# A change to a kernel

A Trainium2 kernel in Tile. Each change is traced through the code before it is run; then its result is given, and at the end why.

## The inputs

From the reference program:

~~~python
D_MODEL = 1024
BATCH = 1
SEQ = 1024
DEPTH = 1
MIX_WIDTH = D_MODEL
POOL_WIDTH = MIX_WIDTH // 2
POOL_WINDOWS = (2, 4, 8, 16)
N_POOL_GROUPS = len(POOL_WINDOWS)
POOL_GROUP_DIM = POOL_WIDTH // N_POOL_GROUPS
ATTN_WIDTH = MIX_WIDTH - POOL_WIDTH
HEAD_DIM = 64
N_ATTN_HEADS = ATTN_WIDTH // HEAD_DIM
DILATED_BRANCHES = ((128, 1), (512, 4), (2048, 16))
ATTN_BLOCK = 128
IN_WIDTH = POOL_WIDTH + 3 * ATTN_WIDTH
N_REL_BUCKETS = 32
REL_MAX_EXACT = N_REL_BUCKETS // 2
REL_MAX_DISTANCE = 2048
N_EXPERTS = 32
TOP_K = 4
D_EXPERT = D_MODEL
SWIGLU_LIMIT = 7.0
SWIGLU_ALPHA = 1.702
MOE_BLOCK = 128
PLE_DIM = 256
NORM_EPS = 1e-6
NEG_INF = -1e30
kernel_name = "hybrid_pool_dilated_attn_moe_ple"
_drawn_inputs = setup_inputs
def setup_inputs(seed: int = 0) -> dict:
    key = jax.random.key(seed)
    ks = jax.random.split(key, 24)
    f32 = jnp.float32
    nrm = lambda k, shape, s: jax.random.normal(k, shape, f32) * s
    gain = lambda k, shape: 1.0 + 0.05 * jax.random.normal(k, shape, f32)
    return {
        "x": nrm(ks[0], (BATCH, SEQ, D_MODEL), 1.0),
        "p": nrm(ks[1], (DEPTH, BATCH, SEQ, PLE_DIM), 1.0),
        "g_mix": gain(ks[2], (DEPTH, D_MODEL)),
        "w_in": nrm(ks[3], (DEPTH, D_MODEL, IN_WIDTH), D_MODEL ** -0.5),
        "w_pool": nrm(ks[4], (DEPTH, N_POOL_GROUPS, POOL_GROUP_DIM, POOL_GROUP_DIM), POOL_GROUP_DIM ** -0.5),
        "pool_scale": gain(ks[5], (DEPTH, POOL_WIDTH)),
        "rel_bias": nrm(ks[6], (N_REL_BUCKETS, N_ATTN_HEADS), 0.5),
        "w_out": nrm(ks[7], (DEPTH, MIX_WIDTH, D_MODEL), MIX_WIDTH ** -0.5),
        "g_ffn": gain(ks[8], (DEPTH, D_MODEL)),
        "w_router": nrm(ks[9], (DEPTH, D_MODEL, N_EXPERTS), D_MODEL ** -0.5),
        "b_router": nrm(ks[10], (DEPTH, N_EXPERTS), 0.01),
        "w_gate_up": nrm(ks[11], (DEPTH, N_EXPERTS, D_MODEL, 2 * D_EXPERT), D_MODEL ** -0.5),
        "b_gate_up": nrm(ks[12], (DEPTH, N_EXPERTS, 2 * D_EXPERT), 0.01),
        "w_down": nrm(ks[13], (DEPTH, N_EXPERTS, D_EXPERT, D_MODEL), D_EXPERT ** -0.5),
        "b_down": nrm(ks[14], (DEPTH, N_EXPERTS, D_MODEL), 0.01),
        "g_ple": gain(ks[15], (DEPTH, D_MODEL)),
        "w_ple_gate": nrm(ks[16], (DEPTH, D_MODEL, D_MODEL), D_MODEL ** -0.5),
        "w_ple_proj": nrm(ks[17], (DEPTH, PLE_DIM, D_MODEL), PLE_DIM ** -0.5),
        "g_final": gain(ks[18], (D_MODEL,)),
    }
def setup_inputs(seed=0):
    import zlib
    import numpy as np
    out = dict(_drawn_inputs(seed))
    spreads = {}
    factors = {'b_gate_up': 8.0, 'b_down': 8.0, 'g_ple': 7.58}
    for name, (base, spread) in spreads.items():
        noise = np.random.default_rng([zlib.crc32(name.encode()), seed]).standard_normal(out[name].shape)
        drawn = base * np.exp(spread * noise) if base else spread * noise
        out[name] = __import__('jax').numpy.asarray(drawn.astype(out[name].dtype))
    for name, factor in factors.items():
        out[name] = (out[name] * factor).astype(out[name].dtype)
    return out
~~~

## The kernel

This version passes the check below. Parts that the changes do not touch are left out, as marked.

~~~python
import math
from contextlib import ExitStack
import numpy as np
import concourse.bass as bass
import concourse.tile as tile
from concourse import mybir
from concourse.bass import ds
from concourse._compat import with_exitstack
F32 = mybir.dt.float32
F32R = mybir.dt.float32r
BF = mybir.dt.bfloat16
I32 = mybir.dt.int32
U32 = mybir.dt.uint32
AF = mybir.ActivationFunctionType
OP = mybir.AluOpType
AX = mybir.AxisListType
PSUM = bass.MemoryType.PSUM
DRAM = bass.MemoryType.DRAM
D = 1024
T = 1024
NT = T // 128
NK = D // 128
NH = 8
NE = 32
NBUCKET = 32
RLEN = 1152
BIG = 1e30
N_MORE = 18
ROOM = 160
def processing_order():
    more, less = list(range(N_MORE)), list(range(N_MORE, NE))
    return [(more if (s + 1) * N_MORE // NE > s * N_MORE // NE else less).pop(0) for s in range(NE)]
RANK = processing_order()
REM = [int(r < N_MORE) for r in RANK]
# ... lines 35 to 46 left out
    add = np.full((1, RLEN), BIG, np.float32)
    add[0, ok] = -np.log(mult[ok].astype(np.float64)).astype(np.float32)
    return onehot, add
def row_bc(ap_1d, n, parts=128):
    return bass.AP(tensor=ap_1d.tensor, offset=ap_1d.offset, ap=[[0, parts], [1, n]])
@with_exitstack
def layer(ctx, tc, x, p, g_mix, w_in, w_pool, pool_scale, rel_bias, w_out, g_ffn, w_router,
# ... lines 54 to 61 left out
    consts = ctx.enter_context(tc.tile_pool(name="consts", bufs=1, side="left"))
    dr = ctx.enter_context(tc.tile_pool(name="dr", bufs=1, space=DRAM))
    ctx.enter_context(tc.manual_schedule())
    ident = consts.tile([128, 128], F32, name="ident")
    def differences(pl):
        io = pl.tile([128, 128], I32, name="io")
        pool.iota(io, pattern=[[1, 128]], base=0, channel_multiplier=-1)
        return io
    iota32 = consts.tile([128, NE], F32, name="iota32")
    pool.iota(iota32, pattern=[[1, NE]], base=0, channel_multiplier=0, allow_small_or_imprecise_dtypes=True)
    def mm3(ps, wh, wl, xh, xl, start, stop):
        pe.matmul(ps, wh, xh, start=start, stop=False)
        pe.matmul(ps, wh, xl, start=False, stop=False)
        pe.matmul(ps, wl, xh, start=False, stop=stop)
    def split(hi, lo, src):
        act.activation(hi, src, AF.Copy)
        dve.tensor_tensor(lo, src, hi.bitcast(F32), OP.subtract)
    def rstd_of(pl, ss):
        v = pl.tile([128, 1], F32, name="rv", bufs=3)
        dve.tensor_scalar(v, ss, 1.0 / D, 1e-6, op0=OP.mult, op1=OP.add)
        s = pl.tile([128, 1], F32, name="rs", bufs=3)
        act.activation(s, v, AF.Sqrt)
        r = pl.tile([128, 1], F32, name="rr", bufs=3)
        dve.reciprocal(r, s)
        a = pl.tile([128, 1], F32, name="ra", bufs=3)
        dve.scalar_tensor_tensor(a, r, v, r, op0=OP.mult, op1=OP.mult)
        dve.tensor_scalar(a, a, -0.5, 1.5, op0=OP.mult, op1=OP.add)
        dve.tensor_tensor(r, r, a, OP.mult)
        return r
    mixa_p = tc.tile_pool(name="mixa", bufs=1, side="left")
    mixa = mixa_p.__enter__()
    mixA = mixa.tile([128, 4, T], F32, name="mixA")
    v_p = tc.tile_pool(name="vp", bufs=1, side="right")
    vp = v_p.__enter__()
    v = vp.tile([128, NT, 512], F32, name="v")
    h_p = tc.tile_pool(name="hp", bufs=1, side="right")
    hp = h_p.__enter__()
    hh = hp.tile([128, NK, T], F32R, name="hh")
    hl = hp.tile([128, NK, T], F32R, name="hl")
    stg_p = tc.tile_pool(name="stg", bufs=1, side="right")
    stg = stg_p.__enter__()
    qk_p0 = tc.tile_pool(name="qk0", bufs=1, side="left")
    qk0 = qk_p0.__enter__()
    xp_p = tc.tile_pool(name="xp", bufs=1, side="left")
    xp = xp_p.__enter__()
    psA_p = tc.tile_pool(name="psA", bufs=1, space=PSUM)
# ... lines 108 to 110 left out
    def load_x(i):
        xt[i] = xp.tile([128, D], F32, name="xt", bufs=2)
        sp.dma_start(xt[i], x[i * 128:(i + 1) * 128, :])
    load_x(0)
    gmix = xp.tile([128, D], F32, name="gmix")
# ... lines 116 to 118 left out
    def load_w(key, src, shape):
        raw[key] = stg.tile([128, 1024], F32, name="wr", bufs=min(3, nstg))
        sp.dma_start(raw[key].rearrange("p (k c) -> p k c", k=shape[0]), src)
    def split_w(key, shape):
        h = stg.tile([128, 1024], F32R, name="wh", bufs=nstg)
        l = stg.tile([128, 1024], F32R, name="wl", bufs=nstg)
        split(h, l, raw.pop(key))
        wh[key] = h.rearrange("p (k c) -> p k c", k=shape[0])
        wl[key] = l.rearrange("p (k c) -> p k c", k=shape[0])
    VS, CS = (2, 512), (8, 128)
    nstg = 4
    def load_v(c):
        load_w(("v", c), win_v[:, 2 * c:2 * c + 2, 1536:2048], VS)
    def load_c(c):
        load_w(c, win_v[:, :, c * 128:(c + 1) * 128], CS)
# ... lines 134 to 137 left out
    def prep(i):
        sq = xp.tile([128, D], F32, name="y", bufs=2)
        ss = xp.tile([128, 1], F32, name="ss", bufs=2)
        act.activation(sq, xt[i], AF.Square, accum_out=ss)
        r = rstd_of(xp, ss)
        dve.scalar_tensor_tensor(sq, xt[i], r, gmix, op0=OP.mult, op1=OP.mult)
        return sq
    def transposes(y, i, bs):
        for b in bs:
            t = psA.tile([128, 4, 128], F32, name="t", bufs=3)
            for k in range(4):
                pe.transpose(t[:, k, :], y[:, (4 * b + k) * 128:(4 * b + k + 1) * 128], ident)
            s = (slice(None), slice(4 * b, 4 * b + 4), slice(i * 128, (i + 1) * 128))
            act.activation(hh[s], t, AF.Copy)
            dve.tensor_tensor(hl[s], t, hh[s].bitcast(F32), OP.subtract)
# ... lines 153 to 155 left out
    def v_gemm(i):
        ps = psA.tile([128, 512], F32, name="z", bufs=4)
        for k in range(NK):
            if i and k >= 6 and i + 1 < NT:
                transposes(ys[i + 1], i + 1, [k - 6])
            key = ("v", k // 2)
            s = (slice(None), k, slice(i * 128, (i + 1) * 128))
            mm3(ps, hh[s], hl[s], wh[key][:, k % 2, :], wl[key][:, k % 2, :], k == 0, k == NK - 1)
        act.activation(v[:, i, :], ps, AF.Copy)
    for i in range(NT):
# ... lines 166 to 176 left out
        if i == 4:
            m = qk0.tile([128, 5, T], F32R, name="qk0")
# ... lines 179 to 184 left out
    stg_p = tc.tile_pool(name="stg2", bufs=1, side="right", reuse_waits="tile")
# ... lines 186 to 189 left out
    up_p = tc.tile_pool(name="up", bufs=1, side="left")
    up = up_p.__enter__()
    cnt = up.tile([128, 16], F32, name="cnt")
    rc = up.tile([128, 16], F32, name="rc")
    pool.iota(cnt, pattern=[[1, 16]], base=1, channel_multiplier=0, allow_small_or_imprecise_dtypes=True)
    dve.reciprocal(rc, cnt)
    wpl = up.tile([128, 4, 128], F32, name="wpl")
    act.dma_start(wpl, w_pool[0].rearrange("g c d -> c g d"))
    psc = up.tile([128, 4], F32, name="psc")
    act.dma_start(psc, pool_scale[0].rearrange("(g d) -> d g", d=128), allow_slow_non_contiguous=True)
    oh = up.tile([NBUCKET, RLEN], F32, name="oh")
    act.dma_start(oh, onehot)
    rb = up.tile([NBUCKET, NH], F32, name="rb")
    act.dma_start(rb, rel_bias)
    am = up.tile([NH, RLEN], F32, name="am")
    act.dma_start(am, row_bc(addm, RLEN, NH))
    rvec = dr.tile([NH, RLEN], F32, name="rvec")
    rrep = dr.tile([NH, 128, RLEN], F32, name="rrep")
    def relative_bias():
        rvs = up.tile([NH, RLEN], F32, name="rvs")
        for c in range(3):
            s = slice(c * 384, (c + 1) * 384)
            ps = psA.tile([NH, 384], F32, name="z", bufs=4)
            pe.matmul(ps, rb, oh[:, s], start=True, stop=True)
            dve.tensor_tensor(rvs[:, s], ps, am[:, s], OP.add)
        act.dma_start(rvec, rvs)
        for h in range(NH):
            act.dma_start(rrep[h],
                          bass.AP(tensor=rvec.tensor, offset=rvec.offset + h * RLEN, ap=[[0, 128], [1, RLEN]]))
    ut = [up.tile([128, 16 + T], F32, name=f"ut{n}", bufs=1) for n in range(4)]
# ... lines 220 to 222 left out
    def z_gemm(c, evac, w=512):
        for n in range(T // w):
            ps = psA.tile([128, 512], F32, name="z", bufs=4)[:, :w]
            s = slice(n * w, n * w + w)
            for k in range(NK):
                mm3(ps, wh[c][:, k, :], wl[c][:, k, :], hh[:, k, s], hl[:, k, s], k == 0, k == NK - 1)
            evac(ps, s)
    def u_evac(g):
        def f(ps, s):
            act.activation(ut[g % 2][:, 16 + s.start:16 + s.stop], ps, AF.Copy)
        return f
    def window(g):
# ... lines 235 to 242 left out
        pl = up.tile([128, T], F32, name="pl", bufs=2)
        tmp = up.tile([128, 16], F32, name="tmp", bufs=2)
# ... lines 245 to 248 left out
    def pool_map(g):
        for half in range(2):
            s = slice(half * 512, half * 512 + 512)
            ps = psA.tile([128, 512], F32, name="z", bufs=4)
            pe.matmul(ps, wpl[:, g, :], pooled[g][:, s], start=True, stop=True)
            act.activation(mixA[:, g, s], ps, AF.Copy, scale=psc[:, g:g + 1])
    QK = {}
    def qk_evac(c):
        pr = c % 4
        if pr not in QK:
            t = (qk.tile([128, 5, T], F32R, name="qk", bufs=3) if pr else qk0.tile([128, 5, T], F32R, name="qk0"))
# ... lines 260 to 277 left out
    for n in range(12):
        if n == 6:
            up_p.__exit__(None, None, None)
            qk_p = tc.tile_pool(name="qk", bufs=1, side="left")
# ... lines 282 to 296 left out
    mixb_p = tc.tile_pool(name="mixb", bufs=1, side="left", reuse_waits="tile")
    mixb = mixb_p.__enter__()
    mixB = mixb.tile([128, 4, T], F32, name="mixB")
    at_p = tc.tile_pool(name="at", bufs=1, side="right", reuse_waits="tile")
    at = at_p.__enter__()
    psB_p = tc.tile_pool(name="psB", bufs=1, space=PSUM, reuse_waits="tile")
    psB = psB_p.__enter__()
    tb = {}
    def load_tb(pr):
        tb[pr] = at.tile([128, 2, T], F32, name="tb", bufs=2)
        for s in range(2):
            sp.dma_start(tb[pr][:, s, :],
                         bass.AP(tensor=rrep.tensor, offset=rrep.offset + (2 * pr + s) * 128 * RLEN + 127,
                                 ap=[[RLEN - 1, 128], [1, T]]))
    SE, LS, ET, PV = {}, {}, {}, {}
    UNIT = [2, 3, 6, 7, 0, 1, 4, 5]
    def qk_unit(u, s):
# ... lines 314 to 317 left out
        ps = psB.tile([128, T], F32, name=f"S{s}")
# ... lines 319 to 324 left out
        if i % 2 == 0 and s == 0:
            LS[u // 2] = at.tile([128, 2, 2], F32, name="ls", bufs=3)
        se = at.tile([128, T], F32, name="se", bufs=NSE)
        mn = at.tile([128, 1], F32, name="mn", bufs=4)
# ... lines 329 to 333 left out
    def t_unit(u, s):
        pr, i = u // 8, UNIT[u % 8]
        if i % 2 == 0:
            ET[u // 2, s] = at.tile([128, 8, 256], F32, name="et", bufs=4)
        se = SE.pop((u, s))
        for j0 in range(0, i + 1, 4):
            j1 = min(i + 1, j0 + 4)
            t = psB.tile([128, 4, 128], F32, name="t", bufs=3)
            for j in range(j0, j1):
                pe.transpose(t[:, j - j0, :], se[:, j * 128:(j + 1) * 128], ident)
            dst = ET[u // 2, s][:, j0:j1, (i % 2) * 128:(i % 2) * 128 + 128]
            act.activation(dst, t[:, :j1 - j0, :], AF.Copy)
        if i % 2 and s:
            dve.reciprocal(LS[u // 2], LS[u // 2])
            lb = at.tile([128, 2, 2, 64], F32, name="lb", bufs=2)
            dve.tensor_copy(lb, LS[u // 2][:, :, :, None].to_broadcast([128, 2, 2, 64]))
            LS[u // 2] = lb
    def pv(w, part):
        pr, ii = w // 4, UNIT[2 * (w % 4)] // 2
        last = 2 * ii + 1
        if part == 0:
            PV[w] = psB.tile([128, 256], F32, name="o", bufs=1)
        o = PV[w]
        for j in range(part * (ii + 1), (part + 1) * (ii + 1)):
            c0 = 128 if j == last else 0
            for s in range(2):
                h = 2 * pr + s
                pe.matmul(o[64 * s:64 * s + 64, c0:], v[:, j, h * 64:(h + 1) * 64],
                          ET[w, s][:, j, c0:], start=(j == 0), stop=(j == last))
        if part == 0:
            return
        t = psB.tile([128, 4, 128], F32, name="t", bufs=3)
        for a in range(2):
            pe.transpose(t[:, a, :], LS[w][:, a].rearrange("p s d -> p (s d)"), ident)
        rl = at.tile([128, 256], F32, name="rl", bufs=1)
        act.activation(rl.rearrange("p (a q) -> p a q", a=2), t[:, :2, :], AF.Copy)
        dve.tensor_tensor(mixB[:, pr, ii * 256:ii * 256 + 256], o, rl, OP.mult)
    wo = {}
    wo_raw = {}
    def load_wo(k):
        wo_raw[k] = at.tile([128, D], F32, name="wor", bufs=NWO)
        sp.dma_start(wo_raw[k], w_out[k * 128:(k + 1) * 128, :])
    def split_wo(k):
        if k % 2 == 0:
            wo[k // 2] = (qk.tile([128, 5, T], F32R, name="qk", bufs=3) if k else
                          qk0.tile([128, 5, T], F32R, name="qk0"))
        t = wo[k // 2]
        split(t[:, 2 * (k % 2)], t[:, 2 * (k % 2) + 1], wo_raw.pop(k))
    SPLIT_AT = {10: 0, 13: 1, 17: 2, 20: 3, 25: 4, 28: 5, 32: 6, 33: 7}
    NSE, NWO, LAG = 5, 1, 2
# ... lines 384 to 405 left out
    rt_p = tc.tile_pool(name="rt", bufs=1, side="right", reuse_waits="tile")
    rt = rt_p.__enter__()
    f3_p = tc.tile_pool(name="f3", bufs=1, side="right", reuse_waits="tile")
    f3 = f3_p.__enter__()
    psC_p = tc.tile_pool(name="psC", bufs=1, space=PSUM, reuse_waits="tile")
    psC = psC_p.__enter__()
    acc = dr.tile([T + ROOM, D], F32, name="acc")
    h2d = dr.tile([T + ROOM, D], F32, name="h2d")
    gates = rt.tile([128, NT, NE], F32, name="gates")
    msk = f3.tile([128, NT, NE], BF, name="msk")
    pc = psC.tile([128, NE], F32, name="pk", bufs=1)
    xr, ms, X1, Y2, RS, XT, LP, GS = {}, {}, {}, {}, {}, {}, {}, {}
    def prep_tile(i):
        xr[i] = f3.tile([128, D], F32, name="xr", bufs=2)
        sp.dma_start(xr[i], x[i * 128:(i + 1) * 128, :])
        h = f3.tile([128, NK, 128], F32R, name="mh", bufs=2)
        l = f3.tile([128, NK, 128], F32R, name="ml", bufs=2)
        for n, m in ((0, mixA), (1, mixB)):
            split(h[:, 4 * n:4 * n + 4, :], l[:, 4 * n:4 * n + 4, :], m[:, :, i * 128:(i + 1) * 128])
        ms[i] = (h, l)
    def out_gemm(i):
        fill = {(1, 4): [(turn_x1, i, 0)]}
        if i:
            fill.update({(0, 2): [(turn_x1, i - 1, 1)], (0, 5): [(logits, i - 1)], (1, 0): [(pick, i - 1)],
                         (1, 6): [(count, i - 1)] + [(turn_mask, 0)] * (i == 5)})
        if i > 1:
            fill.update({(0, 6): [(gate, i - 2)], (1, 2): [(turn_gates, i - 2)], (1, 7): [(down_bias, i - 2)]})
        if i in (1, 3, 5):
            fill[1, 1] = [(bias_parts, i // 2)] + [(bias_loads, i // 2 + 1)] * (i < 5)
        h, l = ms.pop(i)
        X1[i] = f3.tile([128, D], F32, name="x1", bufs=3)
        Y2[i] = f3.tile([128, D], F32, name="y2", bufs=2)
        ss = f3.tile([128, 2], F32, name="ss2", bufs=2)
        for b in range(2):
            ps = psC.tile([128, 512], F32, name=f"x{b}", bufs=2)
            c = slice(512 * b, 512 * b + 512)
            for k in range(NK):
                for f, *args in fill.get((b, k), ()):
                    f(*args)
                t = wo[k // 2]
                mm3(ps, h[:, k, :], l[:, k, :], t[:, 2 * (k % 2), c], t[:, 2 * (k % 2) + 1, c], k == 0, k == NK - 1)
            dve.tensor_tensor(X1[i][:, c], ps, xr[i][:, c], OP.add)
            act.activation(Y2[i][:, c], X1[i][:, c], AF.Square, accum_out=ss[:, b:b + 1])
        dve.tensor_tensor(ss[:, 0:1], ss[:, 0:1], ss[:, 1:2], OP.add)
        RS[i] = rstd_of(f3, ss[:, 0:1])
    def h2_out(i):
        dve.scalar_tensor_tensor(Y2[i], X1[i], RS[i], gffn, op0=OP.mult, op1=OP.mult)
        sp.dma_start(h2d[i * 128:(i + 1) * 128, :], Y2[i])
    def turn_x1(i, b):
        if b == 0:
            XT[i] = f3.tile([128, NK, 128], F32, name="xT", bufs=2)
        t = psC.tile([128, 4, 128], F32, name="t", bufs=2)
        for k in range(4):
            pe.transpose(t[:, k, :], X1[i][:, (4 * b + k) * 128:(4 * b + k + 1) * 128], ident)
        act.activation(XT[i][:, 4 * b:4 * b + 4, :], t, AF.Copy)
    def logits(i):
        lp = psC.tile([NE, 128], F32, name="lp", bufs=1)
        for k in range(NK):
            pe.matmul(lp, wrt[:, k, :], XT[i][:, k, :], start=(k == 0), stop=(k == NK - 1))
        LP[i] = f3.tile([NE, 128], F32, name="lps", bufs=2)
        act.activation(LP[i], lp, AF.Copy)
    def pick(i):
        t = psC.tile([128, 4, 128], F32, name="t", bufs=2)
        pe.transpose(t[:, 0, :NE], LP[i], ident[:NE, :NE])
        lg = f3.tile([128, NE], F32, name="lg", bufs=2)
        dve.scalar_tensor_tensor(lg, t[:, 0, :NE], RS[i], brt, op0=OP.mult, op1=OP.add)
        m8 = f3.tile([128, 8], F32, name="m8", bufs=2)
        dve.max(m8, lg)
        i8 = f3.tile([128, 8], U32, name="i8", bufs=2)
        dve.max_index(i8, m8, lg)
        f8 = f3.tile([128, 4], F32, name="f8", bufs=2)
        dve.tensor_copy(f8, i8[:, :4])
        top = f3.tile([128, 1], F32, name="top", bufs=2)
        dve.tensor_scalar(top, m8[:, 0:1], -1.0, None, op0=OP.mult)
        e4 = f3.tile([128, 4], F32, name="e4", bufs=2)
        es = f3.tile([128, 1], F32, name="es", bufs=2)
        act.activation(e4, m8[:, :4], AF.Exp, bias=top, accum_out=es)
        eq = f3.tile([128, 4, NE], F32, name="eq", bufs=2)
        dve.tensor_tensor(eq, iota32[:, None, :].to_broadcast([128, 4, NE]),
                          f8[:, :, None].to_broadcast([128, 4, NE]), OP.is_equal)
        with nc.allow_low_precision(reason="zeros and ones"):
            dve.tensor_reduce(msk[:, i, :], eq.rearrange("p k e -> p e k"), axis=AX.X, op=OP.add)
        GS[i] = (eq, e4, es)
    def gate(i):
        eq, e4, es = GS[i]
        dve.reciprocal(es, es)
        dve.tensor_tensor(eq, eq, e4[:, :, None].to_broadcast([128, 4, NE]), OP.mult)
        dve.tensor_reduce(gates[:, i, :], eq.rearrange("p k e -> p e k"), axis=AX.X, op=OP.add)
        dve.tensor_scalar(gates[:, i, :], gates[:, i, :], es, None, op0=OP.mult)
    def turn_gates(i):
        t = psC.tile([128, 4, 128], F32, name="t", bufs=2)
        pe.transpose(t[:NE, 0, :], gates[:, i, :], ident)
        GS[i] = f3.tile([96, 128], F32R, name="gs", bufs=2)
        act.activation(GS[i][:NE], t[:NE, 0, :], AF.Copy)
        act.activation(GS[i][2 * NE:], t[:NE, 0, :], AF.Copy)
        dve.tensor_tensor(GS[i][NE:2 * NE], t[:NE, 0, :], GS[i][:NE].bitcast(F32), OP.subtract)
    def down_bias(i):
        g = GS.pop(i)
        for b in range(2):
            c = slice(512 * b, 512 * b + 512)
            t = psC.tile([128, 4, 128], F32, name="t", bufs=2).rearrange("p a b -> p (a b)")
            pe.matmul(t, g, bdn[:, c], start=True, stop=True)
            dve.tensor_tensor(X1[i][:, c], X1[i][:, c], t, OP.add)
        sp.dma_start(acc[i * 128:(i + 1) * 128, :], X1[i])
    def count(i):
        pe.matmul(pc, ones, msk[:, i, :], start=(i == 0), stop=(i == NT - 1))
    def turn_mask(b):
        t = psC.tile([128, 4, 128], F32, name="t", bufs=2)
        pe.matmul(t[:, 0, :], msk[:, 4 * b:4 * b + 4, :].rearrange("p i e -> p (i e)"), identb, start=True, stop=True)
        act.activation(mskT[:, b, :], t[:, 0, :], AF.Copy)
    prep_tile(0)
    prep_tile(1)
    gffn = f3.tile([128, D], F32, name="gffn")
    sp.dma_start(gffn, row_bc(g_ffn, D))
    wrt = f3.tile([128, NK, NE], F32, name="wrt")
    sp.dma_start(wrt, w_router.rearrange("(k p) e -> p k e", p=128))
    gcol = f3.tile([128, NK], F32, name="gcol")
    sp.dma_start(gcol, g_ffn[0].rearrange("(k p) -> p k", p=128), allow_slow_non_contiguous=True)
    brt = f3.tile([128, NE], F32, name="brt")
    sp.dma_start(brt, row_bc(b_router, NE))
# ... lines 526 to 528 left out
    zero = f3.tile([128, D], F32, name="x1", bufs=3)[:ROOM // 2]
    pool.memset(zero, 0.0)
    for t in (acc, h2d):
        for a in range(2):
            act.dma_start(t[T + a * (ROOM // 2):T + (a + 1) * (ROOM // 2), :], zero)
    tri = rt.tile([128, 128], BF, name="tri")
    dve.tensor_scalar(tri, differences(f3), 0.0, None, op0=OP.is_gt)
    ones = rt.tile([128, 128], BF, name="ones")
    dve.memset(ones, 1.0)
    identb = f3.tile([128, 128], BF, name="identb")
    dve.tensor_copy(identb, ident)
    mskT = f3.tile([128, 2, 128], BF, name="mskT")
    pcol = rt.tile([128, 1], F32, name="pcol")
    pool.iota(pcol, pattern=[[0, 1]], base=0, channel_multiplier=1, allow_small_or_imprecise_dtypes=True)
    rank_row = f3.tile([128, NE], F32, name="rank_row")
    base = rt.tile([128, NE], F32, name="base")
    for s in range(NE):
        pool.memset(rank_row[:, s:s + 1], float(RANK[s]))
        pool.memset(base[:, s:s + 1], float(128 + 32 * REM[s]))
    rrow = f3.tile([128, NE], F32, name="rrow")
    dve.tensor_scalar(rrow, iota32, -1.0, 31.0, op0=OP.mult, op1=OP.add)
    rcol = f3.tile([NE, 1], F32, name="rcol")
    dve.tensor_scalar(rcol, pcol[:NE], -1.0, 31.0, op0=OP.mult, op1=OP.add)
    slots = rt.tile([128, 256], BF, name="slots")
    pool.iota(slots[:, :128], pattern=[[1, 128]], base=1, channel_multiplier=0,
              allow_small_or_imprecise_dtypes=True)
    pool.iota(slots[:, 128:], pattern=[[0, 4], [1, 32]], base=129, channel_multiplier=0,
              allow_small_or_imprecise_dtypes=True)
    spare = rt.tile([128, 1], F32, name="spare")
    dve.tensor_scalar(spare, pcol, float(T), None, op0=OP.add)
    quart = rt.tile([128, 1], F32, name="quart")
    sparer = rt.tile([128, 1], F32, name="sparer")
    bt = f3.tile([128, 1], I32, name="bt")
    pool.iota(bt, pattern=[[0, 1]], base=0, channel_multiplier=1)
    qi = f3.tile([128, 1], I32, name="qi")
    dve.tensor_scalar(qi, bt, 5, None, op0=OP.arith_shift_right)
    dve.tensor_copy(quart, qi)
    p31 = f3.tile([128, 1], F32, name="p31")
# ... lines 567 to 569 left out
    own = f3.tile([128, NE], F32, name="own")
    dve.tensor_scalar(own, iota32, p31, None, op0=OP.is_equal)
    maskq = f3.tile([128, 4], F32, name="maskq")
    dve.tensor_scalar(maskq, iota32[:, :4], quart, None, op0=OP.is_equal)
    c7 = rt.tile([128, 1], F32, name="c7")
    aux = rt.tile([128, NT, NE, 6], BF, name="aux")
    for i in range(NT):
        pool.memset(aux[:, i, :, 0], float(128 * i))
    pool.memset(aux[:, :, :, 2], 1.0)
    with nc.allow_low_precision(reason="exact parts"):
        dve.tensor_copy(aux[:, :, :, 1], pcol[:, :, None].to_broadcast([128, NT, NE]))
    bgu = rt.tile([96, 2 * D], BF, name="bgu")
    bdn = f3.tile([96, D], F32R, name="bdn")
    b0 = {}
    def bias_loads(n):
        b0[n] = f3.tile([96, D], F32, name="b0", bufs=1)
        src = b_gate_up[:, (n - 1) * D:n * D] if n else b_down
        for a in range(3):
            sp.dma_start(b0[n][NE * a:NE * a + NE], src)
    def bias_parts(n):
        if n == 0:
            act.activation(bdn, b0[n], AF.Copy)
            dve.tensor_tensor(bdn[2 * NE:], b0[n][2 * NE:], bdn[2 * NE:].bitcast(F32), OP.subtract)
            return
        t = bgu[:, (n - 1) * D:n * D]
        mid, low = slice(NE, 2 * NE), slice(2 * NE, 3 * NE)
        with nc.allow_low_precision(reason="exact parts"):
            pool.tensor_copy(t, b0[n])
            pool.tensor_tensor(b0[n], b0[n], t, OP.subtract)
            pool.tensor_copy(t[mid], b0[n][mid])
            pool.tensor_copy(t[low], b0[n][low])
            pool.tensor_tensor(b0[n][low], b0[n][low], t[low], OP.subtract)
            pool.tensor_copy(t[low], b0[n][low])
    bias_loads(0)
    for i in range(1, NT):
        if i + 1 < NT:
            prep_tile(i + 1)
        out_gemm(i)
        if i + 1 < NT:
            h2_out(i)
    turn_x1(NT - 1, 1)
    logits(NT - 1)
    pick(NT - 1)
    for q in (mixb_p, qk_p, qk_p0, mixa_p):
        q.__exit__(None, None, None)
    mo_p = tc.tile_pool(name="mo", bufs=1, side="left", reuse_waits="tile")
    mo = mo_p.__enter__()
    count(NT - 1)
    turn_mask(1)
    krow = f3.tile([128, NE], F32, name="krow")
    dve.scalar_tensor_tensor(krow, pc, 32.0, rrow, op0=OP.mult, op1=OP.add)
    above = f3.tile([128, NE], F32, name="above")
    dve.tensor_tensor(above, krow, own, OP.mult)
    kcol = f3.tile([128, 1], F32, name="kcol")
    dve.tensor_reduce(kcol, above, axis=AX.X, op=OP.add)
    dve.tensor_scalar(above, krow, kcol, None, op0=OP.is_gt)
    rank = f3.tile([128, 1], F32, name="rank")
    dve.tensor_reduce(rank, above, axis=AX.X, op=OP.add)
    perm2 = rt.tile([128, NE], F32, name="perm2")
    dve.tensor_scalar(perm2, rank_row, rank, None, op0=OP.is_equal)
    bdb = f3.tile([128, 4, NE], BF, name="bdb")
    bdf = mo.tile([128, D], F32, name="al", bufs=2)[:, :128]
# ... lines 632 to 634 left out
    cntc = f3.tile([NE, 2], F32, name="cntc")
    dve.tensor_copy(cntc[:, 0:1], pcol[:NE])
    dve.tensor_scalar(cntc[:, 1:2], kcol[:NE], rcol, 1.0 / 32, op0=OP.subtract, op1=OP.mult)
    h2_out(NT - 1)
    for i in (NT - 2, NT - 1):
        gate(i)
    pm = psC.tile([128, 4, 128], F32, name="t", bufs=2)
    for b in range(2):
        pe.matmul(pm[:, b, :], mskT[:, b, :], bdb.rearrange("p i e -> p (i e)"), start=True, stop=True)
    mp = f3.tile([128, NT, NE], BF, name="mp")
    act.activation(mp, pm[:, :2, :].rearrange("p b (i e) -> p (b i) e", i=4), AF.Copy)
    po = psC.tile([1, 2, NE], F32, name="lp", bufs=1)
    pe.matmul(po[:, 0, :], cntc[:, 0:1], perm2[:NE], start=True, stop=True)
    pe.matmul(po[:, 1, :], cntc[:, 1:2], perm2[:NE], start=True, stop=True)
    pp = psC.tile([128, NT, NE], F32, name="x0", bufs=2)
    pe.matmul(pp, tri, mp, start=True, stop=False)
    for i in range(NT - 1):
        pe.matmul(pp[:, i + 1:, :], ones, mp[:, i:i + 1, :].to_broadcast([128, NT - 1 - i, NE]),
                  start=False, stop=(i == NT - 2))
    order = rt.tile([1, NE], I32, name="order")
    dve.tensor_copy(order, po[:, 0, :])
    over = rt.tile([1, NE], F32, name="over")
    dve.tensor_tensor(over, po[:, 1, :], base[0:1], OP.subtract)
    spill = rt.tile([1, NE + 1], I32, name="spill")
    tot = rt.tile([1, 1], F32, name="tot")
    place = rt.tile([128, NT, NE], F32, name="place")
# ... lines 661 to 663 left out
    for i in (NT - 2, NT - 1):
        turn_gates(i)
    for i in (NT - 2, NT - 1):
        down_bias(i)
# ... lines 668 to 671 left out
    wp_p = tc.tile_pool(name="wp", bufs=1, side="right", reuse_waits="tile")
    wp = wp_p.__enter__()
    psM_p = tc.tile_pool(name="psM", bufs=1, space=PSUM, reuse_waits="tile")
# ... lines 675 to 687 left out
    def load_chunk(c, after=None):
        kind, s, k = chunks[c]
        raws[c] = wp.tile([128, 2048], F32, name="raw", bufs=5)
        if after is not None:
            after.memset(raws[c][:, :1], 0.0)
        if kind in "jp":
            src = w_ple_gate[k * 256:(k + 1) * 256, :] if kind == "p" else w_ple_proj
            sp.dma_start(raws[c].rearrange("p (k c) -> p k c", k=2), src.rearrange("(k p) c -> p k c", p=128))
            return
# ... lines 697 to 699 left out
        if kind == "g":
            sp.dma_start(raws[c], w_gate_up[ds(e, 1), k * 128:(k + 1) * 128, :].rearrange("a p c -> p (a c)"))
        else:
            sp.dma_start(raws[c].rearrange("p (k c) -> p k c", k=2),
                         w_down[ds(e, 1), k * 256:(k + 1) * 256, :].rearrange("a (k p) c -> p (a k) c", p=128))
    def split_half(n):
        c, half = divmod(n, 2)
        h = wp.tile([128, 1024], F32R, name="wh", bufs=8)
        l = wp.tile([128, 1024], F32R, name="wl", bufs=8)
        split(h, l, raws[c][:, 1024 * half:1024 * half + 1024])
        parts[n] = (h, l)
    S = [dict() for _ in range(NE)]
    def onehots(s):
        w = 128 + 128 * REM[s]
        oh = mo.tile([128, NT, 256], BF, name="oh", bufs=1) if s else mo.tile([128, NT, 256], BF, name="ah", bufs=2)
        for i in range(NT):
            dve.tensor_scalar(oh[:, i, :w], slots[:, :w], place[:, i, s:s + 1], None, op0=OP.is_equal)
        S[s]["oh"] = oh
        sel = mo.tile([96, 128], BF, name="sel", bufs=4)
        dve.tensor_copy(sel, perm2[:96, s:s + 1].to_broadcast([96, 128]))
        S[s]["sel"] = sel
    def lists(s, rows=True, gates=True):
        oh = S[s]["oh"]
        ps = psM.tile([128, 2, 6], F32, name="m", bufs=1)
        c = slice(0 if rows else 3, 6 if gates else 3)
        for b in range(1 + REM[s]):
            for i in range(NT):
                pe.matmul(ps[:, b, c], oh[:, i, 128 * b:128 * b + 128], aux[:, i, s, c],
                          start=(i == 0), stop=(i == NT - 1))
        for b in range(1 + REM[s]):
            if gates:
                gate = mo.tile([128, 1], F32, name=f"gate{b}", bufs=4)
                dve.tensor_reduce(gate, ps[:, b, 3:6], axis=AX.X, op=OP.add)
                S[s]["gate", b] = gate
            if not rows:
                continue
            tok = mo.tile([128, 1], F32, name="tok", bufs=2)
            dve.tensor_reduce(tok, ps[:, b, 0:2], axis=AX.X, op=OP.add)
            no = mo.tile([128, 1], F32, name="no", bufs=2)
            dve.tensor_scalar(no, ps[:, b, 2:3], -1.0, 1.0, op0=OP.mult, op1=OP.add)
            idx = mo.tile([128, 1], I32, name=f"idx{b}", bufs=4)
            if b == 0:
                dve.scalar_tensor_tensor(idx, no, spare, tok, op0=OP.mult, op1=OP.add)
                xg = mo.tile([128, D], F32, name="xg", bufs=2)
                src = h2d
            else:
                dve.scalar_tensor_tensor(tok, no, sparer, tok, op0=OP.mult, op1=OP.add)
                dve.scalar_tensor_tensor(idx, tok, 4.0, quart, op0=OP.mult, op1=OP.add)
                xg = mo.tile([128, 256], F32, name="xgr", bufs=3)
                src = h2d4
            pool.indirect_dma_start(out=xg, out_offset=None, in_=src,
                                    in_offset=bass.IndirectOffsetOnAxis(ap=idx[:, :1], axis=0))
            S[s]["idx", b], S[s]["xg", b] = idx, xg
    def gates_turned():
        t = psM.tile([128, 2, 128], F32, name="r", bufs=1)
        for b in range(2):
            pe.transpose(t[:, b, :], gates[:, 4 * b:4 * b + 4, :].rearrange("p i e -> p (i e)"), ident)
        gT = mo.tile([128, D], F32, name="ah", bufs=2)[:, :256]
        act.activation(gT, t.rearrange("p b c -> p (b c)"), AF.Copy)
        t = psM.tile([128, 2, 128], F32, name="r", bufs=1)
        for b in range(2):
            pe.matmul(t[:, b, :], gT[:, 128 * b:128 * b + 128], bdf, start=True, stop=True)
        return t
    def gate_parts(t):
        dve.tensor_copy(gates, t.rearrange("p b (i e) -> p (b i) e", i=4))
        with nc.allow_low_precision(reason="exact parts"):
            for c in range(3, 6):
                dve.tensor_copy(aux[:, :, :, c], gates)
                if c < 5:
                    dve.tensor_tensor(gates, gates, aux[:, :, :, c], OP.subtract)
    def turned(src, names):
        hi, lo = (mo.tile([128, NK, 128], F32R, name=n, bufs=2) for n in names)
        for b in range(2):
            t = psM.tile([128, 4, 128], F32, name=f"d{b}", bufs=1)
            for k in range(4):
                pe.transpose(t[:, k, :], src(4 * b + k), ident)
            split(hi[:, 4 * b:4 * b + 4], lo[:, 4 * b:4 * b + 4], t)
        return hi, lo
    def x_main(s):
        xg = S[s]["xg", 0]
        S[s]["x"] = turned(lambda k: xg[:, k * 128:(k + 1) * 128], ("xh", "xl"))
    def quarters(src, name):
        t = psM.tile([128, 2, 4, 32], F32, name="m", bufs=1)
        for c in range(2):
            pe.transpose(t[:, c].rearrange("p j t -> p (j t)"), src[:, 128 * c:128 * c + 128], ident)
        d = mo.tile([128, 4, 2, 32], F32, name=name, bufs=3)
        act.activation(d.rearrange("p j c t -> p c j t"), t, AF.Copy)
        return d.rearrange("p j c t -> p (j c) t")
    def x_rem(s):
        if REM[s]:
            S[s]["xr"] = quarters(S[s]["xg", 1], "xr")
    def bias(ps, sel, b):
        pe.matmul(ps, sel, bgu[:, 512 * b:512 * b + 512], start=True, stop=False)
    def gu_chunk(s, k, c):
        xh, xl = S[s]["x"]
        if k == 0:
            S[s]["gu"] = {}
        for b in (2, 3, 0, 1):
            if k == 0:
                S[s]["gu"][b] = psM.tile([128, 512], F32, name=f"gu{b}", bufs=1)
                bias(S[s]["gu"][b], S[s]["sel"], b)
            h, l = parts[2 * c + b // 2]
            w = slice(512 * (b % 2), 512 * (b % 2) + 512)
            mm3(S[s]["gu"][b], xh[:, k, :], xl[:, k, :], h[:, w], l[:, w], False, k == NK - 1)
    def gu_rem(s, k, c):
# ... lines 805 to 807 left out
        if k == 0:
            S[s]["gur"] = psM.tile([128, 512], F32, name="r", bufs=1)
# ... lines 810 to 816 left out
    def swiglu(pairs):
        sg, uc = [], []
        for g, u, w in pairs:
            sg.append(mo.tile([128, 512], F32, name="sg", bufs=3)[:, :w])
            uc.append(mo.tile([128, w], F32, name=f"uc{w}", bufs=2))
# ... lines 822 to 830 left out
    def act_all(s):
        gu = S[s]["gu"]
        pairs = [(gu[f], gu[2 + f], 512) for f in range(2)]
        if REM[s]:
            r = S[s]["gur"]
            pairs.append((r[:, :256], r[:, 256:], 256))
        S[s]["a"] = swiglu(pairs)
    def a_main(s):
        a = S[s]["a"]
        S[s]["ad"] = turned(lambda k: a[k // 4][:, (k % 4) * 128:(k % 4) * 128 + 128], ("ah", "al"))
    def a_rem(s):
        if REM[s]:
            S[s]["atr"] = quarters(S[s]["a"][2], "atr")
    def down_chunk(s, kp, c):
        if kp == 0:
            S[s]["d"] = [psM.tile([128, 512], F32, name=f"d{b}", bufs=1) for b in range(2)]
        for kk in range(2):
            k = 2 * kp + kk
            h, l = parts[2 * c + kk]
            for b in range(2):
                w = slice(512 * b, 512 * b + 512)
                mm3(S[s]["d"][b], S[s]["ad"][0][:, k, :], S[s]["ad"][1][:, k, :], h[:, w], l[:, w],
                    k == 0, k == NK - 1)
    def down_rem(s, kp, c):
        if not REM[s]:
            return
        raw = raws[c].rearrange("p (k c) -> p k c", k=2)
        if kp == 0:
            S[s]["dr"] = psM.tile([128, 256], F32, name="r", bufs=1)
        for kk in range(2):
            k = 2 * kp + kk
            for j in range(4):
                pe.matmul(S[s]["dr"][32 * j:32 * j + 32, :], S[s]["atr"][:, k, :],
                          raw[:, kk, 256 * j:256 * j + 256], start=(k == 0), stop=(k == NK - 1))
    def add_rows(dst, idx, src):
        pool.indirect_dma_start(out=dst, out_offset=bass.IndirectOffsetOnAxis(ap=idx[:, :1], axis=0),
                                in_=src, in_offset=None, compute_op=OP.add)
    def y_out(s):
        y = mo.tile([128, D], F32, name="y", bufs=2)
        for b in range(2):
            act.activation(y[:, 512 * b:512 * b + 512], S[s]["d"][b], AF.Copy, scale=S[s]["gate", 0])
        add_rows(acc, S[s]["idx", 0], y)
        if REM[s]:
            y = mo.tile([128, 256], F32, name="yr", bufs=2)
            act.activation(y, S[s]["dr"], AF.Copy, scale=S[s]["gate", 1])
            add_rows(acc4, S[s]["idx", 1], y)
        S[s].clear()
    LOADS, FIRST, SPLITS = 4, 1, 4
# ... lines 879 to 884 left out
        load_chunk(c, after=pool)
# ... lines 886 to 895 left out
    def spill_blocks():
        dve.tensor_scalar(over, over, 0.0, 127.0, op0=OP.max, op1=OP.add)
        dve.tensor_copy(spill[:, :NE], over)
        dve.tensor_scalar(spill[:, :NE], spill[:, :NE], 7, None, op0=OP.arith_shift_right)
        dve.tensor_copy(over, spill[:, :NE])
        dve.tensor_reduce(tot, over, axis=AX.X, op=OP.add)
        dve.tensor_copy(spill[:, NE:], tot)
    pr_ = {}
    def load_p(i):
        pr_[i] = mo.tile([128, 256], F32, name="xgr", bufs=3)
        act.dma_start(pr_[i], p[i * 128:(i + 1) * 128, :])
    pT = {}
    def turn_p(i):
        pt = pr_.pop(i)
        pT[i] = [mo.tile([128, 2, 128], F32R, name=n, bufs=3) for n in ("xr", "atr")]
        t = psM.tile([128, 4, 128], F32, name="mr"[i % 2], bufs=1)
        for k in range(2):
            pe.transpose(t[:, k, :], pt[:, k * 128:(k + 1) * 128], ident)
        split(pT[i][0], pT[i][1], t[:, :2, :])
# ... lines 915 to 959 left out
    with tc.If(total > 0):
        with tc.For_i(0, NE, 1) as i:
            nb = nc.values_load(spill[0:1, ds(i, 1)], min_val=0, max_val=T // 128)
            with tc.For_i(0, nb, 1):
                e = sp.value_load(order[0:1, ds(i, 1)], min_val=0, max_val=NE - 1)
                col = mo.tile([128, NT], F32, name="col", bufs=1)
# ... lines 966 to 968 left out
                ax = mo.tile([128, NT, 6], BF, name="ax", bufs=1)
                dve.tensor_copy(ax[:, :, None, :], aux[:, :, ds(i, 1), :])
                sel = mo.tile([96, 128], BF, name="sel", bufs=4)
                dve.tensor_copy(sel, perm2[:96, ds(i, 1)].to_broadcast([96, 128]))
                oh = mo.tile([128, NT, 256], BF, name="oh", bufs=1)
                for t in range(NT):
                    dve.tensor_scalar(oh[:, t, :128], slots[:, :128], col[:, t:t + 1], None, op0=OP.is_equal)
                ps = psM.tile([128, 6], F32, name="m", bufs=1)
                for t in range(NT):
                    pe.matmul(ps, oh[:, t, :128], ax[:, t, :], start=(t == 0), stop=(t == NT - 1))
                gate = mo.tile([128, 1], F32, name="gate0", bufs=4)
                dve.tensor_reduce(gate, ps[:, 3:6], axis=AX.X, op=OP.add)
                tok = mo.tile([128, 1], F32, name="tok", bufs=2)
                dve.tensor_reduce(tok, ps[:, 0:2], axis=AX.X, op=OP.add)
                no = mo.tile([128, 1], F32, name="no", bufs=2)
                dve.tensor_scalar(no, ps[:, 2:3], -1.0, 1.0, op0=OP.mult, op1=OP.add)
                idx = mo.tile([128, 1], I32, name="idx0", bufs=4)
                dve.scalar_tensor_tensor(idx, no, spare, tok, op0=OP.mult, op1=OP.add)
                xg = mo.tile([128, D], F32, name="xg", bufs=2)
                pool.indirect_dma_start(out=xg, out_offset=None, in_=h2d,
                                        in_offset=bass.IndirectOffsetOnAxis(ap=idx[:, :1], axis=0))
                def plain(src):
                    d = mo.tile([128, NK, 128], F32, name="xh", bufs=2)
                    for b in range(2):
                        t4 = psM.tile([128, 4, 128], F32, name="m", bufs=1)
                        for k in range(4):
                            pe.transpose(t4[:, k, :], src(4 * b + k), ident)
                        act.activation(d[:, 4 * b:4 * b + 4, :], t4, AF.Copy)
                    return d
                xT = plain(lambda k: xg[:, k * 128:(k + 1) * 128])
                gu = [psM.tile([128, 512], F32, name=f"gu{b}", bufs=1) for b in range(4)]
                for b in range(4):
                    bias(gu[b], sel, b)
                for k in range(NK):
                    for f in range(2):
                        raw = mo.tile([128, D], F32, name="y", bufs=2)
# ... lines 1005 to 1011 left out
                dn = [psM.tile([128, 512], F32, name=f"d{b}", bufs=1) for b in range(2)]
                for k in range(NK):
                    raw = mo.tile([128, D], F32, name="y", bufs=2)
# ... lines 1015 to 1018 left out
                y = mo.tile([128, D], F32, name="y", bufs=2)
# ... lines 1020 to 1023 left out
    def small_rsqrt(ss, w=1):
        v = mo.tile([128, 2], F32, name="nv", bufs=2)[:, :w]
        dve.tensor_scalar(v, ss, 1.0 / D, 1e-6, op0=OP.mult, op1=OP.add)
        n = mo.tile([128, 2], I32, name="nn", bufs=2)[:, :w]
        dve.tensor_scalar(n, v.bitcast(I32), 1, None, op0=OP.arith_shift_right)
        r = mo.tile([128, 2], F32, name="nr", bufs=2)[:, :w]
        dve.tensor_scalar(r.bitcast(I32), n, -1.0, float(0x5f3759df), op0=OP.mult, op1=OP.add)
        a = mo.tile([128, 2], F32, name="na", bufs=2)[:, :w]
# ... lines 1032 to 1038 left out
    gt = [psM.tile([128, 512], F32, name=f"gu{b}", bufs=1) for b in range(4)]
    gple = mo.tile([128, D], F32, name="oh", bufs=1)
    act.dma_start(gple, row_bc(g_ple, D))
    pj, x2, yn, hT = {}, {}, {}, {}
    def products(i, n, hi_lo, ws, between=None):
        ps = gt[2 * (i % 2):2 * (i % 2) + 2]
        hi, lo = hi_lo
        for b in range(2):
            s = slice(512 * b, 512 * b + 512)
            for k in range(n):
                h, l = ws[k]
                if between and (b, k) == AT:
                    between()
                mm3(ps[b], hi[:, k, :], lo[:, k, :], h[:, s], l[:, s], k == 0, k == n - 1)
        return ps
    def proj(i):
        if i % 2 == 0:
            pj[i] = wp.tile([128, 2048], F32, name="raw", bufs=5)
            pj[i], pj[i + 1] = pj[i][:, :D], pj[i][:, D:]
        ps = products(i, 2, pT.pop(i), [parts[2 * nmain + k] for k in range(2)])
        if i + 2 < NT:
            turn_p(i + 2)
        if i + 3 < NT:
            load_p(i + 3)
        act.activation(pj[i][:, :512], ps[0], AF.Copy)
        dve.tensor_copy(pj[i][:, 512:], ps[1])
    def load_x2(i):
        name, n = (("xg", 2), ("xg", 2), ("al", 2), ("ah", 2), ("ah", 2))[i % 5]
        x2[i] = mo.tile([128, D], F32, name=name, bufs=n)
        sp.dma_start(x2[i], acc[i * 128:(i + 1) * 128, :])
    def squares(i, ss):
        yn[i] = mo.tile([128, D], F32, name="y", bufs=2)
        act.activation(yn[i], x2[i], AF.Square, accum_out=ss)
    def normed(i, r):
        dve.scalar_tensor_tensor(yn[i], x2[i], r, gple, op0=OP.mult, op1=OP.mult)
    def turn(i):
        y = yn.pop(i)
        hT[i] = turned(lambda k: y[:, k * 128:(k + 1) * 128], ("xh", "xl"))
    def tail_out(i, pg, ss):
        hs = []
        for b in range(2):
            c = slice(512 * b, 512 * b + 512)
            h = mo.tile([128, 512], F32, name=("sg", "uc512")[b], bufs=3 - b)
# ... lines 1082 to 1098 left out
    ss2 = mo.tile([128, 3], F32, name="ss2", bufs=1)
# ... lines 1100 to 1115 left out
    gfin = mo.tile([128, D], F32, name="al", bufs=2)
    act.dma_start(gfin, row_bc(g_final, D))
    for i in range(NT):
        if i + 4 < NT:
            load_x2(i + 4)
        ss = mo.tile([128, 3], F32, name="oss", bufs=2)
        def between():
            if i + 1 < NT:
                turn(i + 1)
            if i + 3 < NT:
                squares(i + 3, ss[:, 1:2])
# ... lines 1127 to 1130 left out
_INS = ["x", "p", "g_mix", "w_in", "w_pool", "pool_scale", "rel_bias", "w_out", "g_ffn", "w_router",
        "b_router", "w_gate_up", "b_gate_up", "w_down", "b_down", "g_ple", "w_ple_gate", "w_ple_proj",
        "g_final"]
def kernel(**inputs):
# ... lines 1135 to 1139 left out
    args = [nc.dram_tensor(n, a.shape, mybir.dt.from_np(a.dtype), kind="ExternalInput").ap()
            for n, a in arrays.items()]
    args.append(nc.dram_tensor("out_0", (1, T, D), F32, kind="ExternalOutput").ap())
# ... lines 1143 to 1147 left out
~~~

## The check

Each version is built for the chip and then run in the instruction-level simulator with its race detector on. The run must end, and the outputs must be finite and agree with the reference within bounds. A version can fail by a data race, a semaphore race, a deadlock, NaN or inf, wrong values, a read of memory that it has not written, or a refusal by the build. The simulator fills memory that was never written with NaN and refuses most reads of bytes that still belong to an earlier tile. Tile gives a tile its slot at its first write; tiles of one tag take their slots in the order in which the code first writes them, while other ready work may be reordered; a deadlock over slots is found when the kernel is built. The race detector takes semaphore waits and drains, with what follows from them, as order. Queue order serves between TensorE's matmuls and transposes, except in the row-tile case below; on another engine it does not order a compute instruction's write after an earlier compute instruction's read, whatever the distance. It also counts as data races, when nothing orders them, two engines on one PSUM bank and 32-partition quadrant, reads included; two matmuls from different row tiles of one tiling mode into one bank and quadrant; and two Pool instructions in which different Q7 cores both read or both write the same 16 partitions, the cores being counted from each operand's start partition. A wait on an engine's compute instruction covers its earlier compute instructions. Most reads of SBUF or PSUM bytes last written under another tensor's name are refused, padding included.

## Change 1, to the kernel above

~~~diff
--- before.py
+++ after.py
@@ -424,14 +424,21 @@
             split(h[:, 4 * n:4 * n + 4, :], l[:, 4 * n:4 * n + 4, :], m[:, :, i * 128:(i + 1) * 128])
         ms[i] = (h, l)
     def out_gemm(i):
+        last = i == NT - 1
         fill = {(1, 4): [(turn_x1, i, 0)]}
         if i:
-            fill.update({(0, 2): [(turn_x1, i - 1, 1)], (0, 5): [(logits, i - 1)], (1, 0): [(pick, i - 1)],
-                         (1, 6): [(count, i - 1)] + [(turn_mask, 0)] * (i == 5)})
+            for (b, k), *f in ((TL if last else TN)):
+                fill.setdefault((b, k), []).append((f[0], i - 1, *f[1:]))
+            if i == 5:
+                fill[1, 6].append((turn_mask, 0))
         if i > 1:
-            fill.update({(0, 6): [(gate, i - 2)], (1, 2): [(turn_gates, i - 2)], (1, 7): [(down_bias, i - 2)]})
+            for (b, k), f in (UL if last else UN):
+                fill.setdefault((b, k), []).append((f, i - 2))
+        if last:
+            for (b, k), f in VL:
+                fill.setdefault((b, k), []).append((f, i - 1))
         if i in (1, 3, 5):
-            fill[1, 1] = [(bias_parts, i // 2)] + [(bias_loads, i // 2 + 1)] * (i < 5)
+            fill.setdefault((1, 1), []).extend([(bias_parts, i // 2)] + [(bias_loads, i // 2 + 1)] * (i < 5))
         h, l = ms.pop(i)
         X1[i] = f3.tile([128, D], F32, name="x1", bufs=3)
         Y2[i] = f3.tile([128, D], F32, name="y2", bufs=2)
@@ -499,13 +506,19 @@
         act.activation(GS[i][:NE], t[:NE, 0, :], AF.Copy)
         act.activation(GS[i][2 * NE:], t[:NE, 0, :], AF.Copy)
         dve.tensor_tensor(GS[i][NE:2 * NE], t[:NE, 0, :], GS[i][:NE].bitcast(F32), OP.subtract)
-    def down_bias(i):
+    def down_bias(i, by_pool=False):
         g = GS.pop(i)
+        if by_pool:
+            t2 = f3.tile([128, D], F32, name="xr", bufs=2)
         for b in range(2):
             c = slice(512 * b, 512 * b + 512)
             t = psC.tile([128, 4, 128], F32, name="t", bufs=2).rearrange("p a b -> p (a b)")
             pe.matmul(t, g, bdn[:, c], start=True, stop=True)
-            dve.tensor_tensor(X1[i][:, c], X1[i][:, c], t, OP.add)
+            if by_pool:
+                act.activation(t2[:, c], t, AF.Copy)
+                pool.tensor_tensor(X1[i][:, c], X1[i][:, c], t2[:, c], OP.add)
+            else:
+                dve.tensor_tensor(X1[i][:, c], X1[i][:, c], t, OP.add)
         sp.dma_start(acc[i * 128:(i + 1) * 128, :], X1[i])
     def count(i):
         pe.matmul(pc, ones, msk[:, i, :], start=(i == 0), stop=(i == NT - 1))
@@ -513,6 +526,11 @@
         t = psC.tile([128, 4, 128], F32, name="t", bufs=2)
         pe.matmul(t[:, 0, :], msk[:, 4 * b:4 * b + 4, :].rearrange("p i e -> p (i e)"), identb, start=True, stop=True)
         act.activation(mskT[:, b, :], t[:, 0, :], AF.Copy)
+    TN = (((0, 2), turn_x1, 1), ((0, 5), logits), ((1, 0), pick), ((1, 6), count))
+    UN = ((0, 6), gate), ((1, 2), turn_gates), ((1, 7), down_bias)
+    TL = (((0, 1), turn_x1, 1), ((0, 4), logits), ((0, 6), pick), ((1, 5), count))
+    UL = ((0, 2), gate), ((0, 5), turn_gates), ((1, 0), down_bias)
+    VL = ((1, 1), gate), ((1, 3), turn_gates), ((1, 6), down_bias)
     prep_tile(0)
     prep_tile(1)
     gffn = f3.tile([128, D], F32, name="gffn")
@@ -636,8 +654,7 @@
     dve.tensor_copy(cntc[:, 0:1], pcol[:NE])
     dve.tensor_scalar(cntc[:, 1:2], kcol[:NE], rcol, 1.0 / 32, op0=OP.subtract, op1=OP.mult)
     h2_out(NT - 1)
-    for i in (NT - 2, NT - 1):
-        gate(i)
+    gate(NT - 1)
     pm = psC.tile([128, 4, 128], F32, name="t", bufs=2)
     for b in range(2):
         pe.matmul(pm[:, b, :], mskT[:, b, :], bdb.rearrange("p i e -> p (i e)"), start=True, stop=True)
@@ -661,10 +678,8 @@
     dve.scalar_tensor_tensor(place, pp, 1.0, mp, op0=OP.add, op1=OP.mult)
     dve.tensor_tensor(bdf.rearrange("p (i e) -> p i e", i=4), perm2[:, None, :].to_broadcast([128, 4, NE]),
                       maskq[:, :, None].to_broadcast([128, 4, NE]), OP.mult)
-    for i in (NT - 2, NT - 1):
-        turn_gates(i)
-    for i in (NT - 2, NT - 1):
-        down_bias(i)
+    turn_gates(NT - 1)
+    down_bias(NT - 1, by_pool=True)
     dve.memset(c7, 7.0)
     act.activation(c7, c7, AF.Sigmoid, scale=1.702)
     for q in (psC_p, f3_p):
~~~

### Trace

1. Hunks in order.
 (a) `out_gemm`: the dictionary literals become tables. `TN`/`UN` serve trips 1 to 6, `TL`/`UL`/`VL` trip 7. This affects the order of uses of psC tags `t`, `lp`, `pk` and f3 tags `eq`, `e4`, `es`, `gs`, `xT`, `lps`.
 (b) `down_bias` gains `by_pool`: a new f3 tile under tag `xr` [128,1024] F32, an ACT copy from PSUM, and a Pool add into `X1`.
 (c) The five tables are defined after `turn_mask`.
 (d) `gate(6)` leaves the tail; `gate(7)` stays.
 (e) `turn_gates(6)` and `down_bias(6)` leave the tail; `down_bias(7, by_pool=True)` stays.

2. Do the tables unpack into legal calls? `for (b, k), *f in TN` on `((0, 2), turn_x1, 1)` gives f = [turn_x1, 1], appended as `(turn_x1, i - 1, 1)`. On `((0, 5), logits)` it gives `(logits, i - 1)`. `UN` is a tuple of pairs, so `(b, k), f` binds and `(f, i - 2)` is appended. The consumer `for f, *args in fill.get((b, k), ())` calls each. The inner `b` is later rebound by `for b in range(2)`. The later `gate = mo.tile(...)` in `layer` rebinds the name only after the tables hold the function. `TN` is assigned before `prep_tile(0)`; whichever unprinted line runs trip 0 skips the table, since `if i` is false. Closed.

3. Trips 1 to 6, compared with the old map.
 Trip 1: (0,2) turn_x1(0,1); (0,5) logits(0); (1,0) pick(0); (1,1) bias_parts(0), bias_loads(1); (1,4) turn_x1(1,0); (1,6) count(0). All the same.
 Trip 5: `fill[1, 6].append((turn_mask, 0))` finds the list made by count(4), and count still precedes it. (0,6) gate(3), (1,2) turn_gates(3), (1,7) down_bias(3) as before; (1,1) receives bias_parts(2) through `setdefault`, with no bias_loads because i<5 is false.
 Trip 6 contains no `bias_parts` or `bias_loads`. These trips are unchanged.

4. Trip 7 by hand: (0,1) turn_x1(6,1); (0,2) gate(5); (0,4) logits(6); (0,5) turn_gates(5); (0,6) pick(6); (1,0) down_bias(5); (1,1) gate(6); (1,3) turn_gates(6); (1,4) turn_x1(7,0); (1,5) count(6); (1,6) down_bias(6). No key is shared.
 Producers: `XT[6]` half 0 came at trip 6 (1,4), half 1 at (0,1), both before logits at (0,4). `LP[6]` precedes pick(6). `RS[6]` was set at the end of trip 6. `GS[5]` as a triple came from pick(5) in trip 6; gate(5) reads it, turn_gates(5) replaces it, down_bias(5) pops it. For 6 the order is pick, gate, turn_gates, down_bias. `msk[:, 6, :]` precedes count(6). Nothing is read before its writer is issued.

5. Could a two-slot tag be overrun by the new order? `eq6` takes the slot of `eq4`, whose last use was gate(4) in trip 6; gate(5) has also run. `eq7`, from pick(7) after the loop, takes the slot of `eq5`, finished at (0,2). `e4` and `es` go alike. `gs5`, `gs6`, `gs7`: gs7 takes gs5's slot after down_bias(5). `xT7` takes xT5's slot, last read by logits(5) in trip 6. `X1[7]` with three slots takes X1[4]'s, last used by down_bias(4) and its store in trip 6. Each reuse follows the old tile's last use in issue order.

6. PSUM tag `t`, two banks. Uses in trip 7: turn_x1(6,1), turn_gates(5), pick(6), two of down_bias(5), turn_gates(6), turn_x1(7,0), two of down_bias(6). Every one is evacuated by ACT or DVE inside the same helper, so the third use waits only on instructions already issued. The psC banks are pk 1, x0 2, x1 2, t 2, lp 1, which is 8; none is added. The open `mm3` group sits in an `x0` or `x1` bank while the fillers write `t`, `lp` or `pk`, so no filler's start flag clears its bits; the Trainium skill's PSUM page confines that clearing to the bank and quadrants written. `pc` keeps its order: count(6) in trip 7, count(7) with stop afterwards.

7. Can the queues cross into a cycle? In program order each wait points back: pick(6)'s PE transpose waits for ACT's `LP[6]` copy, which waits for PE's logits; turn_gates(6) waits for DVE's gate(6), which waits for DVE's and ACT's pick(6) results; down_bias(6) waits for ACT and DVE on `GS[6]`. DVE's add of `X1[7]` half 0 is issued after k=7 of block 0, and no earlier instruction needs it. The early placement costs stalls but no backward edge closes a loop.

8. In-place updates of `X1[6]` in trip 7 at (1,6): its readers turn_x1(6,0), turn_x1(6,1) and `h2_out(6)` were issued earlier, so the router and `h2d` see the value before the bias, as required. The same holds for `X1[5]`. `Y2[7]` and its squares come from `X1[7]` alone.

9. New tile `t2` under `xr`. prep_tile gave xr[6] one slot and xr[7] the other; t2 follows xr[7] and therefore takes xr[6]'s slot, whose last reads were the adds of out_gemm(6). The shape matches, so space does not grow, and f3 closes only after `down_bias(7, by_pool=True)`. ACT writes `t2[:, c]` before Pool reads the same columns, so all bytes read are written under that name.

10. Operands of the Pool add. The Trainium skill's PSUM page bars GpSimd from PSUM. `pool.tensor_tensor(X1[i][:, c], X1[i][:, c], t2[:, c], OP.add)` touches SBUF only, the PSUM read being ACT's. Both instructions start at partition 0 and cover 128 partitions, so core k keeps its own 16 partitions. They use disjoint columns. Earlier readers of X1[7] are h2_out(7) on DVE and the turns on PE; Tile's access history orders the Pool write after them, and the SP store after Pool. The arithmetic is one F32 add, as before.

11. After f3 closes, wp may reuse t2's bytes, and `after.memset(raws[c][:, :1], 0.0)` can run on Pool over bytes Pool itself read. Is queue order the only guard? wp opens with `reuse_waits="tile"`, and Tile generates the waits from tile accesses, t2's Pool reads included. A first writer on Pool needs that wait as the earlier Pool work on `b0` did. Part of load_chunk is left out, but the printed pool line covers the reuse.

12. Tail. The leftover loop variable `i` is not relied on: the next use is `for i in range(NT - 1)`. gate(7) precedes turn_gates(7), which precedes down_bias(7). `gates` is complete for i = 0..7 before `gates_turned`, since gate(5), gate(6) and gate(7) each run once. Counting down_bias: 0..4 in trips 2..6, 5 and 6 in trip 7, 7 in the tail, so every `acc` row block is written once. The unprinted part of pick is outside the diff and its order against gate is kept.

13. Nothing found breaks order, lifetime, legality or value. The riskiest new access is Pool's in-place add on `X1[7]` with `t2`; the ACT line `act.activation(t2[:, c], t, AF.Copy)` keeps it out of PSUM and the `xr` slot is free. The small doubt left is the reuse of f3 bytes by wp. The forecast is a pass.

Verdict before the run: it passes the check (chance of passing: 90 in 100).

### Result

The version passed the check.

## Why change 1 passed

A near version was refused by the build:

~~~text
ValueError: I-4245 (InstTensorTensor): ins[0], tensor 't_4240', is in PSUM, which the Pool engine (nc.gpsimd) cannot read or write, and the compiler refuses it. Issue this instruction on nc.vector or nc.scalar, or give it a tensor in SBUF
  line 1153, in kernel: layer(tc, *args)
  line 675, in layer: turn_gates(NT - 1, pool)
  line 508, in turn_gates: eng.tensor_tensor(GS[i][NE:2 * NE], t[:NE, 0, :], GS[i][:NE].bitcast(F32), OP.subtract)
~~~

From that version to this one:

~~~diff
--- before.py
+++ after.py
@@ -500,5 +500,5 @@
         dve.tensor_reduce(gates[:, i, :], eq.rearrange("p k e -> p e k"), axis=AX.X, op=OP.add)
         dve.tensor_scalar(gates[:, i, :], gates[:, i, :], es, None, op0=OP.mult)
-    def turn_gates(i, eng=dve):
+    def turn_gates(i):
         t = psC.tile([128, 4, 128], F32, name="t", bufs=2)
         pe.transpose(t[:NE, 0, :], gates[:, i, :], ident)
@@ -506,12 +506,18 @@
         act.activation(GS[i][:NE], t[:NE, 0, :], AF.Copy)
         act.activation(GS[i][2 * NE:], t[:NE, 0, :], AF.Copy)
-        eng.tensor_tensor(GS[i][NE:2 * NE], t[:NE, 0, :], GS[i][:NE].bitcast(F32), OP.subtract)
-    def down_bias(i, eng=dve):
+        dve.tensor_tensor(GS[i][NE:2 * NE], t[:NE, 0, :], GS[i][:NE].bitcast(F32), OP.subtract)
+    def down_bias(i, by_pool=False):
         g = GS.pop(i)
+        if by_pool:
+            t2 = f3.tile([128, D], F32, name="xr", bufs=2)
         for b in range(2):
             c = slice(512 * b, 512 * b + 512)
             t = psC.tile([128, 4, 128], F32, name="t", bufs=2).rearrange("p a b -> p (a b)")
             pe.matmul(t, g, bdn[:, c], start=True, stop=True)
-            eng.tensor_tensor(X1[i][:, c], X1[i][:, c], t, OP.add)
+            if by_pool:
+                act.activation(t2[:, c], t, AF.Copy)
+                pool.tensor_tensor(X1[i][:, c], X1[i][:, c], t2[:, c], OP.add)
+            else:
+                dve.tensor_tensor(X1[i][:, c], X1[i][:, c], t, OP.add)
         sp.dma_start(acc[i * 128:(i + 1) * 128, :], X1[i])
     def count(i):
@@ -673,6 +679,6 @@
     dve.tensor_tensor(bdf.rearrange("p (i e) -> p i e", i=4), perm2[:, None, :].to_broadcast([128, 4, NE]),
                       maskq[:, :, None].to_broadcast([128, 4, NE]), OP.mult)
-    turn_gates(NT - 1, pool)
-    down_bias(NT - 1, pool)
+    turn_gates(NT - 1)
+    down_bias(NT - 1, by_pool=True)
     dve.memset(c7, 7.0)
     act.activation(c7, c7, AF.Sigmoid, scale=1.702)
~~~

The most exposed place is the tail's move of the last addition to Pool. A matmul result `t` lies in a psC bank. The rule comes from the Trainium skill's PSUM page and from the message: GpSimd cannot touch PSUM, and the build refuses such an operand.

The passing version keeps to it in two lines. `act.activation(t2[:, c], t, AF.Copy)` lets ScalarE read PSUM and write SBUF, and `pool.tensor_tensor(X1[i][:, c], X1[i][:, c], t2[:, c], OP.add)` then has three SBUF operands. In `turn_gates` the subtraction, which reads `t[:NE, 0, :]`, is on `dve`.

The near version called `turn_gates(NT - 1, pool)`, so `eng.tensor_tensor(GS[i][NE:2 * NE], t[:NE, 0, :], ...)` went to Pool; the message names I-4245 and its `ins[0]`, 't_4240', in PSUM. Its `down_bias(NT - 1, pool)` would have given Pool the psum `t` as well, which was not run, since the build had already stopped.

The reordering holds because in trip 7 every filler follows its producer: `logits` (0,4), `pick` (0,6), `gate` (1,1), `turn_gates` (1,3), `down_bias` (1,6) for tile 6.

On a chip. No chip run of this version is shown, and a pass in the simulator leaves that open.

The trace in hindsight. The forecast was right. Step 10 decided it: it gave the bar on GpSimd in PSUM and the SBUF operands of the Pool add, the very rule the near version broke. Recounted: eight PSUM banks, eleven distinct filler keys in trip 7, `t2` in the slot of `xr[6]`, and one `down_bias` per tile all hold. Step 12 was false in one point: it spoke of an unprinted part of `pick`, but `pick` is printed in full, from `def pick(i):` to `GS[i] = (eq, e4, es)`; its conclusion stands. Steps 8 and 10 also listed the earlier readers of `X1` incompletely: ScalarE's `AF.Square` in `out_gemm` reads it too, and it is issued before the bias additions, so the order they found holds. Step 11 leaned partly on left-out lines of `load_chunk` and on Tile's release waits; the pass settles that doubt for the simulator only. Step 2 leaned on an unprinted call for trip 0.

To carry over. When an instruction that reads a matmul or transpose result is moved to Pool, check each operand's memory: a PSUM operand must first be copied to SBUF by ScalarE or VectorE, in every helper that takes the engine as an argument.
